# A change to a kernel

A Trainium2 kernel in Tile for eight cores. Each change is traced through the code before it is run; then its result is given, and at the end why.

## The inputs

From the reference program:

~~~python
D_MODEL = 1024
BATCH = 1
SEQ = 512
DEPTH = 1
DEC_BATCH = 1
DEC_SEQ = 1024
PAST_LEN = 128
D_MIX = D_MODEL
A_WIDTH = D_MIX // 2
B_WIDTH = D_MIX - A_WIDTH
CHUNK = 128
A_HEADS = 4
A_HEAD_DIM = A_WIDTH // A_HEADS
POOL_WINDOWS = (2, 4, 8, 16)
B_GROUPS = len(POOL_WINDOWS)
B_GROUP_DIM = B_WIDTH // B_GROUPS
N_GROUPS = 4
EXPERTS_PER_GROUP = 8
N_EXPERTS = N_GROUPS * EXPERTS_PER_GROUP
TOP_K = 2
D_EXPERT = D_MODEL // 2
ROW_BLOCK = 128
N_MOD = 6
LN_EPS = 1e-5
ALPHA = (2.0 * DEPTH) ** 0.25
BETA = (8.0 * DEPTH) ** -0.25
kernel_name = "hybrid_sgu_pool_hmoe_encoder"
_drawn_inputs = setup_float32
def setup_float32(seed: int = 0) -> dict:
    key = jax.random.key(0)
    ks = jax.random.split(key, 26)
    L = DEPTH
    def nrm(k, shape, s):
        return jax.random.normal(k, shape, jnp.float32) * s
    return {
        "x_prompt": nrm(ks[0], (BATCH, SEQ, D_MODEL), 1.0),
        "x_sample": nrm(ks[1], (DEC_BATCH, DEC_SEQ, D_MODEL), 1.0),
        "c_prompt": nrm(ks[2], (BATCH, D_MODEL), 1.0),
        "c_sample": nrm(ks[3], (DEC_BATCH, D_MODEL), 1.0),
        "w_ada": nrm(ks[4], (L, D_MODEL, N_MOD * D_MODEL), D_MODEL ** -0.5),
        "b_ada": nrm(ks[5], (L, N_MOD * D_MODEL), 0.02),
        "w_in": nrm(ks[6], (L, D_MODEL, 2 * A_WIDTH + B_WIDTH), D_MODEL ** -0.5),
        "v_norm_g": 1.0 + nrm(ks[7], (L, A_WIDTH), 0.02),
        "v_norm_b": nrm(ks[8], (L, A_WIDTH), 0.02),
        "w_spatial": nrm(ks[9], (L, A_HEADS, CHUNK, CHUNK), CHUNK ** -0.5),
        "b_spatial": 1.0 + nrm(ks[10], (L, A_HEADS, CHUNK), 0.1),
        "w_pool": nrm(ks[11], (L, B_GROUPS, B_GROUP_DIM, B_GROUP_DIM), B_GROUP_DIM ** -0.5),
        "pool_scale": 1.0 + nrm(ks[12], (L, B_WIDTH), 0.1),
        "w_out": nrm(ks[13], (L, D_MIX, D_MODEL), BETA * D_MIX ** -0.5),
        "ln1_g": 1.0 + nrm(ks[14], (L, D_MODEL), 0.02),
        "ln1_b": nrm(ks[15], (L, D_MODEL), 0.02),
        "w_route_group": nrm(ks[16], (L, D_MODEL, N_GROUPS), D_MODEL ** -0.5),
        "b_route_group": nrm(ks[17], (L, N_GROUPS), 0.01),
        "w_route_expert": nrm(ks[18], (L, D_MODEL, N_EXPERTS), D_MODEL ** -0.5),
        "b_route_expert": nrm(ks[19], (L, N_GROUPS, EXPERTS_PER_GROUP), 0.01),
        "w_gate_up": nrm(ks[20], (L, N_EXPERTS, D_MODEL, 2 * D_EXPERT), D_MODEL ** -0.5),
        "w_down": nrm(ks[21], (L, N_EXPERTS, D_EXPERT, D_MODEL), BETA * D_EXPERT ** -0.5),
        "ln2_g": 1.0 + nrm(ks[22], (L, D_MODEL), 0.02),
        "ln2_b": nrm(ks[23], (L, D_MODEL), 0.02),
    }
def setup_float32(seed=0):
    import zlib
    import numpy as np
    out = dict(_drawn_inputs(seed))
    spreads = {}
    factors = {'v_norm_g': 5.944,
     'v_norm_b': 8.0,
     'b_route_group': 20.694,
     'b_route_expert': 13.566,
     'ln2_g': 7.961,
     'ln2_b': 8.214,
     'b_spatial': 3.036,
     'pool_scale': 2.76}
    for name, (base, spread) in spreads.items():
        noise = np.random.default_rng([zlib.crc32(name.encode()), seed]).standard_normal(out[name].shape)
        drawn = base * np.exp(spread * noise) if base else spread * noise
        out[name] = __import__('jax').numpy.asarray(drawn.astype(out[name].dtype))
    for name, factor in factors.items():
        out[name] = (out[name] * factor).astype(out[name].dtype)
    return out
def setup_inputs():
    return {k: jnp.asarray(v).astype(jnp.bfloat16) for k, v in setup_float32(0).items()}
~~~

## The kernel

This version passes the check below. Parts that the changes do not touch are left out, as marked.

~~~python
import numpy as np
import ml_dtypes
import concourse.bass as bass
from concourse import mybir
from concourse.libnrt import get_dma_mask_from_physical, logical_to_physical_core_id
from concourse.replica_groups import CoreAddress
F32 = mybir.dt.float32
BF = mybir.dt.bfloat16
I32 = mybir.dt.int32
U32 = mybir.dt.uint32
U16 = mybir.dt.uint16
AF = mybir.ActivationFunctionType
OP = mybir.AluOpType
AX = mybir.AxisListType
ALPHA = 2.0 ** 0.25
EPS = 1e-5
GROUPS = [list(range(8))]
ALL = ("core_a", "core_b", "hbm")
WINDOWS = (2, 4, 8, 16)
CAP = 96
WMAX = 384
NPOS = 21
def input_shard_spec():
    return {}
# ... lines 25 to 71 left out
def kernel(tc, ins, outs):
    nc = tc.nc
    PE, ACT, DVE, POOL, SP = nc.tensor, nc.scalar, nc.vector, nc.gpsimd, nc.sync
# ... lines 75 to 85 left out
    recvb = nc.dram_tensor("recvb", [1536, 1024], BF)
    hrecv = nc.dram_tensor("hrecv", [1536, 1024], BF)
# ... lines 88 to 90 left out
    cp = es.enter_context(tc.tile_pool(name="cp", bufs=1))
    pp = es.enter_context(tc.tile_pool(name="pp", bufs=4, space=bass.MemoryType.PSUM))
    pt = es.enter_context(tc.tile_pool(name="pt", bufs=2, space=bass.MemoryType.PSUM))
    pst = es.enter_context(tc.tile_pool(name="pst", bufs=1, space=bass.MemoryType.PSUM))
    def mm(shape=(128, 512), dt=F32, name="mm"):
        return pp.tile(list(shape), dt, tag="mm", name=name)
    def tp(shape, dt, name="tp"):
        return pt.tile(list(shape), dt, tag="tp", name=name)
    def tt(eng, out, a, b, op):
        return eng.tensor_tensor(out=out, in0=a, in1=b, op=op)
    def after(inst, *earlier):
        for e in earlier:
            tc.add_manual_dep(inst.ins, e.ins.name, mybir.DependencyInfo(mybir.DependencyClass.NoSync, mybir.DependencyReason.DATA),
                              reason="queue order")
    def ts(eng, out, a, s1, s2, o0, o1=None):
        if o1 is None:
            return eng.tensor_scalar(out=out, in0=a, scalar1=s1, scalar2=None, op0=o0)
        else:
            return eng.tensor_scalar(out=out, in0=a, scalar1=s1, scalar2=s2, op0=o0, op1=o1)
    pid = nc.sync.partition_id()
    cf = cp.tile([128, 512], F32, name="cf")
    cb = cp.tile([128, 864], BF, name="cb")
    eid = cp.tile([128, 4], F32, name="eid")
    wgu = cp.tile([128, 24, 1024], BF, tag="wgu", name="wgu")
    wdn = cp.tile([128, 12, 1024], BF, name="wdn")
    wgu3 = cp.tile([128, 8, 1024], BF, name="wgu3")
    wdn3 = cp.tile([128, 4, 1024], BF, name="wdn3")
    modT = cp.tile([128, 2, 48], F32, name="modT")
    vecs = cp.tile([128, 24], F32, name="vecs")
    x1s = cp.tile([128, 1024], BF, name="x1s")
    x1p = cp.tile([64, 1024], BF, name="x1p")
    g2s = cp.tile([128, 1024], BF, name="g2s")
    g2p = cp.tile([128, 1024], BF, name="g2p")
    g2v = cp.tile([128, 2, 8], F32, name="g2v")
    wts = cp.tile([128, 2, 2], F32, name="wts")
    gidx = cp.tile([128, 2, 2], I32, name="gidx")
    idb = cb[:, 0:128]
    idf = cf[:, 0:128]
    epsT = cp.tile([128, 2], F32, name="epsT")
    DVE.memset(epsT[:, 0:1], EPS)
    DVE.memset(epsT[:, 1:2], EPS / (ALPHA * ALPHA))
    ebase = cp.tile([128, 4], F32, name="ebase")
    DVE.memset(ebase[:], float(np.e))
    mhalf = cp.tile([128, 2, 1], F32, name="mhalf")
    DVE.memset(mhalf[:], -0.5)
    junk = cp.tile([128, 2], F32, name="junk")
    def warm(k, *earlier):
        ps = mm(name="warm")
        for _ in range(k):
            after(PE.matmul(ps[:], lhsT=cb[:, 256:384], rhs=cb[:, 0:512], start=True, stop=True), *earlier)
    def mod(b, i, kt=None):
        return modT[:, b, 8 * i:8 * i + 8] if kt is None else modT[:, b, 8 * i + kt:8 * i + kt + 1]
    fp_cm = tc.tile_pool(name="fp", bufs=1)
    fp = fp_cm.__enter__()
    crow = fp.tile([16, 128], BF, name="crow")
    wada = wgu3
    bada = fp.tile([1, 768], BF, tag="up", name="bada")
    vrow = fp.tile([24, 128], BF, name="vrow")
# ... lines 149 to 155 left out
    win = cp.tile([128, 8, 1536], BF, tag="big", name="win")
    win_v = ins["w_in"][0].rearrange("(k p) n -> p k n", p=128)
    def load_win(i):
        SP.dma_start(out=win[:, :, 512 * i:512 * i + 512], in_=win_v[:, :, 512 * i:512 * i + 512])
    xA = fp.tile([128, 1024], BF, tag="dg0", name="xA")
    xB = fp.tile([128, 1024], BF, tag="dg1", name="xB")
    xC = fp.tile([32, 1024], BF, name="xC")
# ... lines 163 to 165 left out
    last = pid > 6
    def rng(v, hi):
        return nc.s_assert_within(v, 0, hi, skip_runtime_bounds_check_because="pid < 8 keeps the rows inside the tensor")
# ... lines 169 to 175 left out
    POOL.dma_start(out=vrow[0:4, :], in_=ins["v_norm_g"].rearrange("a (k c) -> (a k) c", c=128))
    POOL.dma_start(out=vrow[4:8, :], in_=ins["pool_scale"].rearrange("a (k c) -> (a k) c", c=128))
    POOL.dma_start(out=vrow[8:16, :], in_=ins["ln1_g"].rearrange("a (k c) -> (a k) c", c=128))
    POOL.dma_start(out=vrow[16:24, :], in_=ins["ln1_b"].rearrange("a (k c) -> (a k) c", c=128))
    POOL.dma_start(out=cf[:], in_=cf_d[:, :])
    wr = fp.tile([128, 8, 36], BF, name="wr")
    br = fp.tile([1, 36], BF, name="br")
    POOL.dma_start(out=br[:, 0:4], in_=ins["b_route_group"][:, :])
    POOL.dma_start(out=br[:, 4:36], in_=ins["b_route_expert"].rearrange("a g e -> a (g e)"))
    vnb = fp.tile([128, 512], BF, tag="vnb", name="vnb")
    bsA = fp.tile([1, 4, 192], BF, tag="bsA", name="bsA")
    POOL.dma_start(out=bsA[:, :, 64:192], in_=ins["b_spatial"][:, :, :])
    bb = fp.tile([128, 1544], BF, tag="bb", name="bb")
    b1 = bb[:, 0:768].rearrange("p (g t) -> p g t", g=4)
    b2 = bb[:, 768:1536].rearrange("p (g t) -> p g t", g=4)
    wsS = fp.tile([128, 4, 128], BF, tag="wsS", name="wsS")
    wsP = fp.tile([64, 4, 128], BF, tag="wsP", name="wsP")
    wpool = fp.tile([128, 4, 128], BF, name="wpool")
    ws_v = ins["w_spatial"][0].rearrange("h q p -> q h p")
    wsq = ws_v[bass.ds(par * 64, 64), :, :]
    def load_expert(j, parts=(0, 1, 2)):
        gu = wgu3[:, 0:8, :] if j == 3 else wgu[:, 8 * j:8 * j + 8, :]
        dn = wdn3[:, 0:4, :] if j == 3 else wdn[:, 4 * j:4 * j + 4, :]
        for q in parts:
            if q < 2:
                SP.dma_start(out=gu[:, 4 * q:4 * q + 4, :],
                             in_=ins["w_gate_up"][0][bass.ds(pid + 8 * j, 1), 512 * q:512 * q + 512, :].rearrange(
                                 "e (k p) n -> p (e k) n", p=128))
            else:
                SP.dma_start(out=dn, in_=ins["w_down"][0][bass.ds(pid + 8 * j, 1)].rearrange("e (k p) n -> p (e k) n", p=128))
    ACT.activation(out=junk[:, 0:1], in_=epsT[:, 0:1], func=AF.Silu)
    silc = fp.tile([16, 128], BF, name="silc")
    s_i = ACT.activation(out=silc[:], in_=crow[:], func=AF.Silu)
    after(ACT.activation(out=junk[:, 1:2], in_=epsT[:, 0:1], func=AF.Gelu_apprx_tanh), s_i)
    ct_ps = tp([128, 16], BF)
    PE.transpose(ct_ps[:], silc[:], idb[0:16, 0:16])
    cT = fp.tile([128, 16], BF, name="cT")
    DVE.tensor_copy(out=cT[:], in_=ct_ps[:])
    cTv = cT[:].rearrange("p (b k) -> p k b", b=2)
    adaS = [fp.tile([2, 256], F32, name="adaS1"), fp.tile([2, 512], F32, name="adaS2")]
    adaR = [fp.tile([32, 128], F32, name="adaR1"), fp.tile([64, 128], F32, name="adaR2")]
    def ada(part):
        c0, c1 = ((0, 256), (256, 768))[part]
        ps = mm((2, c1 - c0))
        PE.matmul(ps[:], lhsT=cb[0:1, 256:258], rhs=bada[:, c0:c1], start=True, stop=False)
        for kt in range(8):
            last_ada = PE.matmul(ps[:], lhsT=cTv[:, kt, :], rhs=wada[:, kt, c0:c1], start=False, stop=(kt == 7))
        DVE.tensor_copy(out=adaS[part][:], in_=ps[:])
        return last_ada
    def ada_send(part):
        with tc.collective(replica_groups=GROUPS, shared_outs=[adaR[part][:]], sems=1) as cc:
            inc = cc.remote_dma_broadcast_einops(
                adaR[part][:], adaS[part][:], remote_sem=cc.sems[0], repeat="R b (k c) -> S (R b k) c",
                sizes={"c": 128, "b": 2, "k": 2 + 2 * part})
            cc.wait_inc(cc.sems[0], inc, acquire=[adaR[part][:]])
    def ada_vectors(part, *earlier):
        k, n, o = ((2, 32, 0), (4, 64, 16))[part]
        m_ps = tp([128, n], F32)
        m_i = PE.transpose(m_ps[:], adaR[part][:], idf[0:n, 0:n])
        after(m_i, *earlier)
        DVE.tensor_copy(out=modT[:, :, o:o + 8 * k].rearrange("p b (r k) -> p r b k", r=8),
                        in_=m_ps[:].rearrange("p (r b k) -> p r b k", r=8, b=2))
        return m_i
    a_i = ada(0)
    wout = cp.tile([128, 8, 1024], BF, tag="wa", name="wout")
# ... lines 241 to 244 left out
        DVE.tensor_copy(out=cell, in_=adaS[0][0:1, 255:256])
# ... lines 246 to 260 left out
    xT = fp.tile([128, 8, 288], BF, tag="xT", name="xT")
    for (src, n, c0) in ((xA, 128, 0), (xB, 128, 160), (xC, 32, 128)):
        ps = mm([128, 8, n], BF, name="xps")
# ... lines 264 to 272 left out
    DVE.tensor_copy(out=vecs[:], in_=v_ps[:])
# ... lines 274 to 276 left out
    sc1 = fp.tile([128, 2, 8], F32, name="sc1")
    ts(DVE, sc1[:], modT[:, :, 8:16], 1.0, None, OP.add)
    hT = fp.tile([128, 8, 288], BF, tag="hT", name="hT")
# ... lines 280 to 286 left out
    def rsqrt(out, var, eps):
        n, k = var.shape[0], var.shape[1]
        tt(POOL, out, var, eps[0:n].unsqueeze(1).to_broadcast([n, k, 1]), OP.add)
        tt(POOL, out, out, mhalf[0:n, 0:k], OP.pow)
    vn = fp.tile([128, 2, 512], BF, name="vn")
    vg = fp.tile([128, 2, 512], F32, tag="vg", name="vg")
    st = fp.tile([128, 2, 6], F32, name="st")
    mv = fp.tile([128, 2, 2], F32, name="mv")
    sd = fp.tile([128, 2, 2], F32, name="sd")
    for t, (c0, c1) in enumerate(((0, 128), (160, 288))):
        ps = mm()
# ... lines 298 to 300 left out
        DVE.bn_stats(out=st[:, t, :], in_=vg[:, t, :])
        DVE.bn_aggr(out=mv[:, t, :], in_=st[:, t, :])
    zp = fp.tile([128, 2, 512], BF, name="zp")
    for t, (c0, c1) in enumerate(((64, 160), (160, 288))):
        ps = mm()
# ... lines 306 to 310 left out
    DVE.tensor_copy(out=wout[0:1, 0, 0:1], in_=adaS[1][0:1, 511:512])
# ... lines 312 to 319 left out
    wsT = fp.tile([128, 4, 192], BF, name="wsT")
    ps = tp([128, 4, 192], BF)
# ... lines 322 to 324 left out
    DVE.tensor_copy(out=wsT[:], in_=ps[:])
    Cc = fp.tile([128, 4, 192], F32, tag="Cc", name="Cc")
    for h2 in range(2):
        ps = mm((128, 2, 192))
# ... lines 329 to 333 left out
    DVE.tensor_copy(out=eid[:], in_=bb[:, 1536:1540])
    up = fp.tile([128, 2, 4, 192], BF, tag="up", name="up")
    uT, plT = up[:, 0], up[:, 1]
    mixT = fp.tile([128, 8, 192], BF, tag="mixT", name="mixT")
    def pool1(g2):
        ps = mm((128, 2, 192))
        for gg in range(2):
            g = 2 * g2 + gg
            PE.matmul(ps[:, gg, :], lhsT=zp[0:96, 0, 128 * g:128 * g + 128], rhs=b1[0:96, g, :], start=True, stop=False)
            PE.matmul(ps[:, gg, 64:192], lhsT=zp[:, 1, 128 * g:128 * g + 128], rhs=b2[:, g, 64:192], start=False, stop=True)
        ACT.copy(out=plT[:, 2 * g2:2 * g2 + 2, :], in_=ps[:])
    def pool2(g2):
        ps = mm((128, 2, 192))
        for gg in range(2):
            g = 2 * g2 + gg
            PE.matmul(ps[:, gg, :], lhsT=wpool[:, g, :], rhs=plT[:, g, :], start=True, stop=True)
        for gg in range(2):
            g = 2 * g2 + gg
            ACT.activation(out=mixT[:, 4 + g, :], in_=ps[:, gg, :], func=AF.Copy, scale=vecs[:, 4 + g:5 + g])
    sgt = []
    def gate1(h2):
        ps = mm((128, 2, 192))
        for hh in range(2):
            h = 2 * h2 + hh
            PE.matmul(ps[:, hh, 0:64], lhsT=vn[:, 0, 128 * h:128 * h + 128], rhs=wsT[:, h, 0:64], start=True, stop=True)
            PE.matmul(ps[:, hh, 64:192], lhsT=vn[:, 1, 128 * h:128 * h + 128], rhs=wsT[:, h, 64:192], start=True, stop=True)
        tmp = fp.tile([128, 2, 192], F32, tag="dg%d" % h2, name="sgt")
        for hh in range(2):
            h = 2 * h2 + hh
            DVE.scalar_tensor_tensor(out=tmp[:, hh, :], in0=ps[:, hh, :], scalar=vecs[:, h:h + 1], in1=Cc[:, h, :],
                                     op0=OP.mult, op1=OP.add)
        sgt.append(tmp)
    def u_mm(m):
        ps = mm((128, 224))
        for kt in range(8):
            u_i = PE.matmul(ps[:], lhsT=win[:, kt, 128 * m:128 * m + 128], rhs=hT[:, kt, 64:288], start=(kt == 0), stop=(kt == 7))
        ACT.activation(out=uT[:, m, 0:64], in_=ps[:, 0:64], func=AF.Gelu_apprx_tanh)
        ACT.activation(out=uT[:, m, 64:192], in_=ps[:, 96:224], func=AF.Gelu_apprx_tanh)
        return u_i
# ... lines 373 to 376 left out
    gA = fp.tile([128, 2, 8], F32, name="gA")
    ts(DVE, gA[:], modT[:, :, 16:24], 1.0 / ALPHA, None, OP.mult)
    AB = fp.tile([128, 2, 2, 8], F32, name="AB")
    sc2 = fp.tile([128, 2, 8], F32, name="sc2")
# ... lines 381 to 384 left out
    wq = fp.tile([128, 2, 8, 37], BF, name="wq")
    wc = fp.tile([128, 2, 8, 36], BF, name="wc")
# ... lines 387 to 399 left out
    late = cp.tile([128, 12, 1024], BF, tag="big", name="late")
# ... lines 401 to 404 left out
    def diag(i, b, slot, eng):
        dg = late[:, slot, :].rearrange("p (k c) -> p k c", c=128)
        src = AB[:, i, b] if i < 2 else g2v[:, b, :]
        return tt(eng, dg, idb.unsqueeze(1).to_broadcast([128, 8, 128]),
           src.unsqueeze(2).to_broadcast([128, 8, 128]), OP.mult)
    def rows(i, b, slot, *earlier):
        n = 128 if b or i == 2 else 64
        dst = ((Ar, Br, (g2p, g2s))[i])[b]
        for hf in range(2):
            ps = mm()
            PE.matmul(ps[0:n, :], lhsT=cb[:, 256:256 + n], rhs=late[:, slot, 512 * hf:512 * hf + 512], start=True, stop=True)
            if i == 2 and hf:
                DVE.tensor_copy(out=dst[0:n, 512:1024], in_=ps[0:n, :])
            else:
                after(ACT.copy(out=dst[0:n, 512 * hf:512 * hf + 512], in_=ps[0:n, :]), *earlier)
    for (i, b, slot, eng) in ((0, 1, 0, POOL), (1, 1, 1, POOL), (0, 0, 8, POOL), (1, 0, 9, POOL)):
        diag(i, b, slot, eng)
    csb = fp.tile([128, 2, 72], F32, name="csb")
    for b in range(2):
        ps = mm((128, 72))
        for kt in range(8):
            PE.matmul(ps[:, 0:36], lhsT=cb[:, 256:384], rhs=wq[:, b, kt, 0:36], start=(kt == 0), stop=(kt == 7))
        for kt in range(8):
            PE.matmul(ps[:, 36:72], lhsT=cb[:, 256:384], rhs=wc[:, b, kt, :], start=(kt == 0), stop=False)
        PE.matmul(ps[:, 36:72], lhsT=cb[0:1, 256:384], rhs=br[:, :], start=False, stop=True)
        DVE.tensor_copy(out=csb[:, b, :], in_=ps[:])
    yT = fp.tile([128, 8, 192], BF, tag="hT", name="yT")
    sq = fp.tile([128, 8, 192], BF, tag="sq", name="sq")
    lgp = [pst.tile([128, 256], F32, tag="lgP", name="lgP"), pst.tile([128, 256], F32, tag="lgS", name="lgS")]
    tiles = ((1, 64, 192), (0, 0, 64))
    def stats(m):
        for b, c0, c1 in tiles:
            PE.matmul(lgp[b][0:c1 - c0, 0:37], lhsT=yT[:, m, c0:c1], rhs=wq[:, b, m, :], start=(m == 0), stop=(m == 7))
    for m in range(8):
        ps = mm((128, 192))
        order = [4, 5, 6, 7, 0, 1, 2, 3]
        for i, kt in enumerate(order):
# ... lines 442 to 452 left out
    for b, c0, c1 in tiles:
        for m in range(8):
            l_i = PE.matmul(lgp[b][0:c1 - c0, 37:38], lhsT=sq[:, m, c0:c1], rhs=cb[:, 384:385], start=(m == 0), stop=(m == 7))
    nat = []
    for (n, c0) in ((128, 64), (64, 0)):
        ps = tp([n, 1024], BF)
        for kt in range(8):
            after(PE.transpose(ps[:, 128 * kt:128 * kt + 128], yT[:, kt, c0:c0 + n], idb), l_i)
        nat.append(ps)
    lg = cp.tile([128, 2, 40], F32, name="lg")
    sv = fp.tile([128, 2, 4], F32, name="sv")
    DVE.memset(lg[64:128, 1, :], 0.0)
    DVE.memset(sv[64:128, 1, :], 1.0)
    for t, n in enumerate((128, 64)):
        DVE.tensor_copy(out=lg[0:n, t, 0:38], in_=lgp[1 - t][0:n, 0:38])
    tt(DVE, sv[:, :, 0:1], lg[:, :, 36:37], lg[:, :, 36:37], OP.mult)
    tt(DVE, sv[:, :, 0:1], lg[:, :, 37:38], sv[:, :, 0:1], OP.subtract)
    ts(DVE, sv[:, :, 0:1], sv[:, :, 0:1], 0.0, None, OP.max)
    ACT.activation(out=sv[:, :, 1], in_=sv[:, :, 0], func=AF.Sqrt, bias=epsT[:, 1:2])
    DVE.reciprocal(out=sv[:, :, 1], in_=sv[:, :, 1])
# ... lines 473 to 481 left out
        DVE.scalar_tensor_tensor(out=lg[0:n, t, 0:36], in0=csb[0:n, b, 0:36], scalar=sv[0:n, t, 2:3], in1=lg[0:n, t, 0:36],
                                 op0=OP.mult, op1=OP.add)
        DVE.scalar_tensor_tensor(out=lg[0:n, t, 0:36], in0=lg[0:n, t, 0:36], scalar=sv[0:n, t, 1:2], in1=csb[0:n, b, 36:72],
                                 op0=OP.mult, op1=OP.add)
    gm = cp.tile([128, 2, 1], F32, name="gm")
    gs = fp.tile([128, 2, 4], F32, name="gs")
    m1 = fp.tile([128, 2, 1], F32, name="m1")
    DVE.tensor_reduce(out=gm[:], in_=lg[:, :, 0:4], axis=AX.X, op=OP.max)
    tt(DVE, gs[:], lg[:, :, 0:4], gm[:].to_broadcast([128, 2, 4]), OP.is_equal)
    tt(DVE, gs[:], gs[:], cf[:, 277:281].unsqueeze(1).to_broadcast([128, 2, 4]), OP.mult)
    DVE.tensor_reduce(out=m1[:], in_=gs[:], axis=AX.X, op=OP.max)
    tt(DVE, gs[:], gs[:], m1[:].to_broadcast([128, 2, 4]), OP.is_equal)
    ts(DVE, gs[:], gs[:], -1.0, 1e30, OP.add, OP.mult)
    el = fp.tile([128, 2, 4, 8], F32, name="el")
    tt(DVE, el[:], lg[:, :, 4:36].rearrange("p t (g e) -> p t g e", g=4),
       gs[:].unsqueeze(3).to_broadcast([128, 2, 4, 8]), OP.add)
    mx = cp.tile([128, 2, 8], F32, name="mx")
    ix = cp.tile([128, 2, 8], U32, name="ix")
    rt = fp.tile([128, 2, 2], F32, name="rt")
# ... lines 501 to 503 left out
        DVE.max(out=mx[:, t, :], in_=e_t)
        DVE.max_index(out=ix[:, t, :], in_max=mx[:, t, :], in_values=e_t)
    DVE.tensor_copy(out=rt[:, 0, :], in_=ix[:, 0, 0:2])
    rt_i = DVE.tensor_copy(out=rt[0:64, 1, :], in_=ix[0:64, 1, 0:2])
    ps = tp([4, 128], F32)
    PE.transpose(ps[:], rt[:].rearrange("p t v -> p (t v)"), idf)
    rtT = fp.tile([4, 128], F32, tag="wsS", name="rtT")
    rtT_i = DVE.tensor_copy(out=rtT[:], in_=ps[:])
    rtR = fp.tile([32, 128], F32, name="rtR")
# ... lines 513 to 518 left out
    after(DVE.tensor_copy(out=h2n[1][0:1, 0:1], in_=h2n[0][0:1, 0:1]), h_i)
    tt(POOL, h2n[1], xn[1], Ar[0], OP.mult)
    h_i = tt(POOL, h2n[1], h2n[1], Br[0], OP.add)
    ge = cp.tile([128, 2, 4], F32, name="ge")
    den = cp.tile([128, 2, 2], F32, name="den")
# ... lines 524 to 536 left out
    ps = tp([128, 32], F32)
    PE.transpose(ps[:], rtR[:], idf[0:32, 0:32])
    info = cp.tile([128, 32], F32, name="info")
    DVE.tensor_copy(out=info[:], in_=ps[:])
    M12 = fp.tile([128, 32, 4], F32, name="M12")
    tt(DVE, M12[:], info[:].unsqueeze(2).to_broadcast([128, 32, 4]), eid[:].unsqueeze(1).to_broadcast([128, 32, 4]), OP.is_equal)
    Mb = fp.tile([128, 4, 16], BF, name="Mb")
# ... lines 544 to 546 left out
    Cu = fp.tile([128, 4, 16], BF, name="Cu")
    Cf = Cu[:].rearrange("p j t -> p (j t)")
    DVE.tensor_tensor_scan(out=Cf, data0=cf[:, 136:200], data1=Mf, initial=0.0, op0=OP.mult, op1=OP.add)
# ... lines 550 to 555 left out
    ovc = fp.tile([128, 4, 9], F32, name="ovc")
    xt = fp.tile([128, 4], F32, name="xt")
    xi = cp.tile([128, 4], F32, name="xi")
    dj = fp.tile([128, 4], F32, name="dj")
    tt(DVE, ovc[:], nps[:].unsqueeze(2).to_broadcast([128, 4, 9]), cf[:, 268:277].unsqueeze(1).to_broadcast([128, 4, 9]), OP.is_gt)
    DVE.tensor_reduce(out=xt[:], in_=ovc[:], axis=AX.X, op=OP.add)
    DVE.tensor_tensor_scan(out=xi[:], data0=cf[:, 137:141], data1=xt[:], initial=0.0, op0=OP.mult, op1=OP.add)
    tt(DVE, dj[:], xi[:], xt[:], OP.subtract)
    DVE.scalar_tensor_tensor(out=dj[:], in0=dj[:], scalar=128.0, in1=cf[:, 264:268], op0=OP.mult, op1=OP.add)
    ad = fp.tile([128, 2, 4, 16], F32, tag="Cc", name="ad")
    tt(DVE, ad[:, 0], rkv, cf[:, 200:264].rearrange("p (j t) -> p j t", t=16), OP.add)
    DVE.scalar_tensor_tensor(out=ad[:, 1], in0=rkv, scalar=float(WMAX), in1=dj[:].unsqueeze(2).to_broadcast([128, 4, 16]),
                             op0=OP.is_ge, op1=OP.mult)
    tt(DVE, ad[:, 0], ad[:, 0], ad[:, 1], OP.add)
    tt(DVE, ad[:, 0], ad[:, 0], Mb[:], OP.mult)
    tk = fp.tile([128, 16], F32, name="tk")
    DVE.tensor_reduce(out=tk[:], in_=ad[:, 0].rearrange("p j t -> p t j"), axis=AX.X, op=OP.add)
    posi = fp.tile([128, 3, 16], I32, name="posi")
    posb = fp.tile([128, 2, 16], BF, name="posb")
    ts(DVE, posi[:, 2, :], tk[:], -1.0, None, OP.add)
    DVE.tensor_scalar(out=posi[:, 0, :], in0=posi[:, 2, :], scalar1=127, scalar2=None, op0=OP.bitwise_and)
    DVE.tensor_scalar(out=posi[:, 1, :], in0=posi[:, 2, :], scalar1=7, scalar2=None, op0=OP.arith_shift_right)
    DVE.tensor_copy(out=posb[:], in_=posi[:, 0:2, :])
    iob = cb[:, 512:640]
    ohs = late[:, 8:10, :].rearrange("p a (b c) -> p (a b) c", c=128)
    ohb = fp.tile([128, 16, NPOS], BF, tag="bb", name="ohb")
    tt(DVE, ohb[:], iob[:, 0:NPOS].unsqueeze(1).to_broadcast([128, 16, NPOS]),
       posb[:, 1, :].unsqueeze(2).to_broadcast([128, 16, NPOS]), OP.is_equal)
    DVE.tensor_copy(out=tk[:], in_=posi[:, 0, :])
    Mc = fp.tile([128, 16], BF, name="Mc")
    with nc.allow_low_precision("counts up to 4"):
        DVE.tensor_reduce(out=Mc[:], in_=Mb[:].rearrange("p j t -> p t j"), axis=AX.X, op=OP.add)
# ... lines 588 to 591 left out
    vals = fp.tile([128, 16, 3], BF, name="vals")
    POOL.tensor_copy(out=vals[:], in_=cb[:, 768:816].rearrange("p (t v) -> p t v", v=3))
    ts(DVE, vals[:, :, 2], rk2[:], 1.0, None, OP.add)
    R2 = fp.tile([128, 16, 3, NPOS], BF, tag="vg", name="R2")
# ... lines 596 to 613 left out
    rq = cp.tile([128, 4, NPOS], F32, name="rq")
    DVE.tensor_copy(out=rq[:, 0:3, :], in_=rp[:])
    warm(13, rp_last)
    gidf = cp.tile([128, NPOS], F32, name="gidf")
    tokx = cp.tile([128, NPOS], I32, name="tokx")
    tt(DVE, tokx[:], rq[:, 0, :], rq[:, 1, :], OP.add)
    tt(DVE, gidf[:], rq[:, 0, :], rq[:, 1, :], OP.add)
    xr8 = cp.tile([128, 8, 1024], BF, tag="wa", name="xr8")
    xslot = [xr8[:, p, :] for p in range(8)] + [late[:, p, :] for p in (0, 1, 5, 7)]
    def gather(idx_ap, src, xr, *earlier):
        g_i = POOL.indirect_dma_start(out=xr, out_offset=None, in_=src[:, :],
                                in_offset=bass.IndirectOffsetOnAxis(ap=idx_ap.bitcast(U32), axis=0),
                                bounds_check=1535, oob_is_err=False)
        after(g_i, *earlier)
        return xr
    xrs = [gather(tokx[:, p:p + 1], hrecv, xslot[p]) for p in range(9)]
    c_i = POOL.tensor_copy(out=wgu[0:1, 16, 0:1], in_=xr8[0:1, 5, 0:1])
    POOL.tensor_copy(out=wgu[0:1, 20, 0:1], in_=xr8[0:1, 5, 0:1])
    xrs += [gather(tokx[:, p:p + 1], hrecv, xslot[p], c_i) for p in range(9, 12)]
    POOL.tensor_copy(out=wgu3[0:1, 0, 0:1], in_=xr8[0:1, 7, 0:1])
    POOL.tensor_copy(out=ln1r[0:1, :, 0], in_=xr8[0:1, 6:8, 0])
    gate_i = POOL.tensor_copy(out=ln2r[0:1, :, 0], in_=xr8[0:1, 6:8, 0])
    wf = cp.tile([1, 4, 5], F32, name="wf")
    njs = cp.tile([1, 4], F32, name="njs")
    DVE.scalar_tensor_tensor(out=njs[:], in0=gidf[0:1, 0:4], scalar=0.0, in1=nps[0:1, :], op0=OP.mult, op1=OP.add)
# ... lines 639 to 643 left out
    wid = cp.tile([1, 4, 5], I32, name="wid")
    DVE.tensor_copy(out=wid[:], in_=wf[:])
    rsum = cp.tile([128, NPOS], F32, name="rsum")
    neg = cp.tile([128, NPOS], F32, name="neg")
# ... lines 648 to 658 left out
    ridx = cp.tile([128, NPOS], I32, name="ridx")
# ... lines 660 to 666 left out
    novf = cp.tile([1, 10], F32, name="novf")
    novc = cp.tile([1, 9, 3], F32, name="novc")
    tt(DVE, novc[:], cf[0:1, 281:290].unsqueeze(2).to_broadcast([1, 9, 3]),
       xi[0:1, 0:3].unsqueeze(1).to_broadcast([1, 9, 3]), OP.is_ge)
    DVE.tensor_reduce(out=novf[:, 1:10], in_=novc[:], axis=AX.X, op=OP.add)
    DVE.tensor_copy(out=novf[:, 0:1], in_=xi[0:1, 3:4])
    novi = cp.tile([1, 10], I32, name="novi")
    DVE.tensor_copy(out=novi[:], in_=novf[:])
    fp_cm.__exit__(None, None, None)
    bp = es.enter_context(tc.tile_pool(name="bp", bufs=1))
    ET = mybir.EngineType
    ENGS = [ET.PE, ET.Activation, ET.DVE]
    gi = bp.tile([128, 2, 2], I32, name="gi")
    gf = bp.tile([128, 2, 2], F32, name="gf")
    eqo = bp.tile([128, 2, 2, 8], F32, name="eqo")
    Mo = bp.tile([128, 2, 8], BF, name="Mo")
    rko = bp.tile([128, 2, 2, 1], F32, name="rko")
    gidp = bp.tile([128, 1], I32, name="gidp")
    wtp = bp.tile([128, 1], F32, name="wtp")
    c7 = bp.tile([128, 32], I32, name="c7")
    c7f = bp.tile([128, 32], F32, name="c7f")
    vld = bp.tile([128, 32], BF, name="vld")
    c8 = bp.tile([128, 32, 8], BF, name="c8")
    cnt = bp.tile([1, 8, 8], F32, name="cnt")
    cmx = bp.tile([1, 1], F32, name="cmx")
    cmi = bp.tile([1, 1], I32, name="cmi")
    def widths(j, *earlier):
        loads, vals = nc.values_load_multi_w_load_instructions(
            wid[0:1, j, :], engines=ENGS, min_val=1, max_val=512,
            skip_runtime_bounds_check_because="computed with max 1, min 384 and as 1 or 512")
        if earlier:
            after(loads[2], *earlier)
        rng_ = lambda v, hi: nc.s_assert_within(v, 1, hi, skip_runtime_bounds_check_because="computed within these bounds")
        w, d1, d2, t1, t2 = (rng_(v, hi) for v, hi in zip(vals, (WMAX, 512, 512, 128, 128)))
        regs = []
        for eng in (PE, ACT, DVE):
            shp = {"w": [(1, w)], "d1": [(1, d1)], "d2": [(1, d2)]}
            if eng is PE:
                shp.update({"t1": [(1, t1)], "t2": [(1, t2)]})
            else:
                for b, t in ((1, t1), (2, t2)):
                    shp["s%d" % b] = [(128, 4), (1, t)]
                    shp["x%d" % b] = [(384, 4), (1, t)]
            rs = {k: eng.shape_register(7 * j + i) for i, k in enumerate(shp)}
            ks = list(shp)
            for part in ((ks[:4], ks[4:]) if eng is PE else (ks[:3], ks[3:])):
                eng.move_shape([rs[k] for k in part], [shp[k] for k in part])
            regs.append(rs)
        return regs
    shapes = [widths(j) for j in range(2)]
    class Block:
        def __init__(self, xr, rows, gu_w, dn_w, sh):
            self.xr, self.rows, self.gu_w, self.dn_w, self.sh = xr, rows, gu_w, dn_w, sh
            self.n = len(xr)
        def sz(self, ap, e, i):
            return ap if self.sh is None or i not in self.sh[e] else ap.shape_from_register(self.sh[e][i])
    def b_tr(blk, *earlier):
        blk.xg = bp.tile([128, 8, 384], BF, tag="xg", bufs=2, name="xg")
        for b in range(blk.n):
            xps = (tp([128, 4, 128], BF), pst.tile([128, 4, 128], BF, tag=("lgP", "lgS")[ntr[0] % 2], name="xps"))
            ntr[0] += 1
            for kt in (0, 4, 1, 5, 2, 6, 3, 7):
                after(PE.matmul(blk.sz(xps[kt // 4][:, kt % 4, :], 0, "t%d" % b), lhsT=blk.xr[b][:, 128 * kt:128 * kt + 128],
                                rhs=blk.sz(idb, 0, "t%d" % b), start=True, stop=True, is_transpose=True), *earlier)
            for e, eng, k0 in ((1, ACT, 0), (2, DVE, 4)):
                dst, src = blk.xg[:, k0:k0 + 4, 128 * b:128 * b + 128], xps[k0 // 4][:]
                dst, src = blk.sz(dst, e, "x%d" % b), blk.sz(src, e, "s%d" % b)
                if eng is DVE:
                    DVE.tensor_copy(out=dst, in_=src)
                elif blk.sh is None or b == 0:
                    ACT.copy(out=dst, in_=src)
                else:
                    ACT.activation(out=dst, in_=src, func=AF.Copy)
    def b_gu(blk, middle=None):
        W = 128 * blk.n
        su = sus[nblk[0] % 2]
        nblk[0] += 1
        blk.aT = bp.tile([128, 4, 384], BF, tag="aT", bufs=2, name="aT")
        for m in range(4):
            gps, ups = mm((128, W), name="gps"), mm((128, W), name="ups")
            for o, ps in ((0, gps), (512, ups)):
                for kt in range(8):
                    blk.mm = PE.matmul(blk.sz(ps[:], 0, "w"), lhsT=blk.gu_w(kt, o + 128 * m), rhs=blk.sz(blk.xg[:, kt, 0:W], 0, "w"),
                              start=(kt == 0), stop=(kt == 7))
            ACT.activation(out=blk.sz(su[:, 0, m, 0:W], 1, "w"), in_=blk.sz(gps[:], 1, "w"), func=AF.Silu)
            DVE.tensor_copy(out=blk.sz(su[:, 1, m, 0:W], 2, "w"), in_=blk.sz(ups[:], 2, "w"))
            blk.mul = tt(DVE, blk.aT[:, m, 0:W], su[:, 0, m, 0:W], su[:, 1, m, 0:W], OP.mult)
            if m == 1 and middle is not None:
                middle()
    def b_dn(blk):
        for b in reversed(range(blk.n)):
            yb = ybs[nyb[0] % 6]
            nyb[0] += 1
            for hf in range(2):
                ps = mm(name="yps")
                for k in range(4):
                    PE.matmul(blk.sz(ps[:], 0, "d%d" % b), lhsT=blk.aT[:, k, 128 * b:128 * b + 128],
                              rhs=blk.sz(blk.dn_w(k, 512 * hf), 0, "d%d" % b), start=(k == 0), stop=(k == 3))
                if hf == 0:
                    ACT.activation(out=blk.sz(yb[:, 0:512], 1, "d%d" % b), in_=blk.sz(ps[:], 1, "d%d" % b), func=AF.Copy)
                else:
                    blk.last = DVE.tensor_copy(out=blk.sz(yb[:, 512:1024], 2, "d%d" % b), in_=blk.sz(ps[:], 2, "d%d" % b))
            sc = POOL.indirect_dma_start(out=sendb[:, :], out_offset=bass.IndirectOffsetOnAxis(ap=blk.rows[b].bitcast(U32), axis=0),
                                         in_=yb[:], in_offset=None, bounds_check=1535, oob_is_err=False)
            if blk.sh is not None:
                for prev in scs:
                    tc.declare_no_dep(sc.ins, prev.ins, reason="return rows of distinct slots are distinct")
                scs.append(sc)
    sus, ybs, nyb, nblk, scs, ntr = [], [], [0], [0], [], [0]
    for i in range(2):
        su = bp.tile([128, 2, 4, 384], BF, name="su%d" % i)
        if i == 0:
            after(ACT.activation(out=su[:, 0], in_=cb[:, 256:257].unsqueeze(2).to_broadcast([128, 4, 384]), func=AF.Copy, scale=0.0), silu_i)
            after(DVE.memset(su[:, 1].rearrange("p b c -> p (b c)").bitcast(F32), 0.0), ridx_i)
        else:
            after(POOL.memset(su[:].rearrange("p a b c -> p (a b c)").bitcast(F32), 0.0), gate_i)
        sus.append(su)
    for i in range(6):
        yb = bp.tile([128, 1024], BF, name="yb%d" % i)
        fence = POOL.memset(yb[:].bitcast(F32), 0.0)
        after(fence, gate_i)
        ybs.append(yb)
    dgw = bp.tile([128, 2, 128], BF, name="dgw")
    dgp = bp.tile([128, 64], BF, name="dgp")
    ts(DVE, g2v[:], modT[:, :, 40:48], 1.0 / ALPHA, None, OP.mult)
    for b, slot in ((0, 4), (1, 6)):
        after(diag(2, b, slot, POOL), fence)
    def static_block(j):
        return Block(xrs[3 * j:3 * j + 3], [ridx[:, p:p + 1] for p in range(3 * j, 3 * j + 3)],
                     lambda kt, c: (wgu3[:, kt, c:c + 128] if j == 3 else wgu[:, 8 * j + kt, c:c + 128]),
                     lambda k, c: (wdn3[:, k, c:c + 512] if j == 3 else wdn[:, 4 * j + k, c:c + 512]), shapes[j])
    blocks = []
    def own_a():
        after(DVE.tensor_reduce(out=den[:, :, 0:1], in_=ge[:], axis=AX.X, op=OP.add), blocks[0].mul)
        after(ts(DVE, wts[:, :, 0:1], den[:, :, 1:2], 1.0, None, OP.add), blocks[0].mul)
        tt(DVE, wts[:, :, 0:1], wts[:, :, 0:1], den[:, :, 0:1], OP.mult)
        DVE.reciprocal(out=wts[:, :, 0:1], in_=wts[:, :, 0:1])
        tt(DVE, wts[:, :, 1:2], wts[:, :, 0:1], den[:, :, 1:2], OP.mult)
        after(DVE.tensor_copy(out=gi[:], in_=ix[:, :, 0:2]), blocks[0].mul)
        DVE.tensor_scalar(out=gi[:], in0=gi[:], scalar1=7, scalar2=None, op0=OP.bitwise_and)
        DVE.tensor_copy(out=gf[:], in_=gi[:])
        tt(DVE, eqo[:], gf[:].unsqueeze(3).to_broadcast([128, 2, 2, 8]),
           cf[:, 128:136].unsqueeze(1).unsqueeze(1).to_broadcast([128, 2, 2, 8]), OP.is_equal)
        tt(DVE, Mo[:], eqo[:, :, 0, :], eqo[:, :, 1, :], OP.add)
        after(DVE.tensor_copy(out=c7f[:], in_=info[:]), blocks[0].mul)
        ts(DVE, vld[:], c7f[:], 64.0, None, OP.is_lt)
        DVE.tensor_copy(out=c7[:], in_=c7f[:])
        DVE.tensor_scalar(out=c7[:], in0=c7[:], scalar1=7, scalar2=None, op0=OP.bitwise_and)
        DVE.tensor_copy(out=c7f[:], in_=c7[:])
        tt(DVE, c8[:], c7f[:].unsqueeze(2).to_broadcast([128, 32, 8]), cf[:, 128:136].unsqueeze(1).to_broadcast([128, 32, 8]), OP.is_equal)
        tt(DVE, c8[:], c8[:], vld[:].unsqueeze(2).to_broadcast([128, 32, 8]), OP.mult)
        for v in range(2):
            after(tt(POOL, dgw[:, v, :], idb, wts[:, 0, v:v + 1].to_broadcast([128, 128]), OP.mult), fence)
    def own_b():
        ps = tp([128, 2, 8], F32)
        PE.matmul(ps[:, 0, :], lhsT=cb[:, 128:256], rhs=Mo[:, 0, :], start=True, stop=True)
        PE.matmul(ps[:, 1, :], lhsT=cb[:, 128:256], rhs=Mo[:, 1, :], start=True, stop=False)
        PE.matmul(ps[:, 1, :], lhsT=cb[:, 256:384], rhs=Mo[:, 0, :], start=False, stop=True)
        tt(DVE, eqo[:], eqo[:], ps[:].unsqueeze(2).to_broadcast([128, 2, 2, 8]), OP.mult)
        DVE.tensor_reduce(out=rko[:], in_=eqo[:], axis=AX.X, op=OP.add)
        ro = rko[:].rearrange("p t v a -> p t (v a)")
        ts(DVE, gf[:], gf[:], float(CAP), None, OP.mult)
        tt(DVE, gf[:], gf[:], ro, OP.add)
        ts(DVE, ro, ro, float(CAP), float(8 * CAP - CAP), OP.is_ge, OP.mult)
        tt(DVE, gf[:], gf[:], ro, OP.add)
        DVE.tensor_copy(out=gidx[:], in_=gf[:])
        for v in range(2):
            SP.dma_start(out=gidp[64 * v:64 * v + 64, :], in_=gidx[0:64, 1, v:v + 1])
            SP.dma_start(out=wtp[64 * v:64 * v + 64, :], in_=wts[0:64, 1, v:v + 1])
        cn = mm((1, 256))
        PE.matmul(cn[:], lhsT=cb[:, 256:257], rhs=c8[:].rearrange("p a b -> p (a b)"), start=True, stop=True)
        DVE.tensor_reduce(out=cnt[:], in_=cn[:].rearrange("p (r v c) -> p r c v", r=8, v=4), axis=AX.X, op=OP.add)
        DVE.tensor_reduce(out=cmx[:], in_=cnt[:].rearrange("p a b -> p (a b)"), axis=AX.X, op=OP.max)
        DVE.tensor_copy(out=cmi[:], in_=cmx[:])
    def next_tr(j):
        if j < 4:
            if j >= 2:
                shapes.append(widths(j, blocks[j - 2].mul))
            blocks.append(static_block(j))
            b_tr(blocks[j], *[b.mm for b in blocks[-2:-1]])
    next_tr(0)
    b_gu(blocks[0], lambda: next_tr(1))
    nov = nc.values_load(novi[0:1, 0:1], min_val=0, max_val=9)
    hcopy = nc.dram_tensor("hcopy", [1536, 1024], BF)
    with tc.If(nov > 0):
        SP.dma_start(out=hcopy[:, :], in_=hrecv[:, :])
    own_a()
    b_gu(blocks[1], lambda: next_tr(2))
    own_b()
    b_dn(blocks[0])
    b_dn(blocks[1])
    b_gu(blocks[2], lambda: next_tr(3))
    b_gu(blocks[3])
    big = nc.values_load(cmi[0:1, 0:1], min_val=0, max_val=192)
    b_dn(blocks[2])
    after(tt(DVE, dgp[:], idb[:, 0:64], idb[:, 64:128], OP.add), blocks[3].mul)
    tt(DVE, dgp[:], dgp[:], wtp[:].to_broadcast([128, 64]), OP.mult)
    b_dn(blocks[3])
    with tc.For_i(0, nov, 1) as b:
        e = nc.values_load(novi[0:1, bass.ds(b + 1, 1)], engines=[mybir.EngineType.SP], min_val=0, max_val=3)
        ib = bp.tile([128, 1], I32, name="ib")
        rb = bp.tile([128, 1], I32, name="rb")
        DVE.tensor_copy(out=ib[:], in_=tokx[:, bass.ds(b + 12, 1)])
        DVE.tensor_copy(out=rb[:], in_=ridx[:, bass.ds(b + 12, 1)])
        SP.dma_start(out=wgu3[:], in_=ins["w_gate_up"][0][bass.ds(e * 8 + pid, 1)].rearrange("e (k p) n -> p (e k) n", p=128))
        SP.dma_start(out=wdn3[:], in_=ins["w_down"][0][bass.ds(e * 8 + pid, 1)].rearrange("e (k p) n -> p (e k) n", p=128))
        xl = bp.tile([128, 1024], BF, name="xl")
        blk = Block([gather(ib[:], hcopy, xl[:])], [rb[:]], lambda kt, c: wgu3[:, kt, c:c + 128],
                    lambda k, c: wdn3[:, k, c:c + 512], None)
        b_tr(blk)
        b_gu(blk)
        b_dn(blk)
    fin_t = cp.tile([128, 16640], BF, tag="wgu", name="fin")
    fin = fin_t[:, 0:16384].rearrange("p (q r f) -> p q r f", q=2, r=8)
# ... lines 881 to 884 left out
    def give_back(lo, hi, sem):
        inc = cc.remote_dma_broadcast_einops(
            recvb[lo:hi, :], sendb[lo:hi, :], remote_sem=sem, rearrange="R (S a) c -> S (R a) c", sizes={"a": CAP})
        cc.wait_inc(sem, inc, acquire=[recvb[lo:hi, :]])
    give_back(0, 8 * CAP, cc.sems[5])
    with tc.If(big > CAP):
        give_back(8 * CAP, 16 * CAP, cc.sems[7])
    lo8 = cp.tile([128, 8, 1024], BF, tag="wa", name="lo8")
    outS = bp.tile([128, 1024], BF, name="outS")
    outP = bp.tile([64, 1024], BF, name="outP")
    for t, dst, n in ((1, x1p, 64), (0, x1s, 128)):
        for k in range(2):
            after(tt(DVE, dst[:], (xn[t], dst[:])[k], ln1r[0:n, k, :], (OP.mult, OP.add)[k]), blocks[3].last)
    rows(2, 0, 4)
    rows(2, 1, 6)
    warm(20)
    work = ((1, 64, x1p, outP), (0, 128, x1s, outS))
    gathers = ((gidp[:, 0:1], 4), (gidx[:, 0, 0:1], 0), (gidx[:, 0, 1:2], 1))
    for idx, slot in gathers:
        POOL.indirect_dma_start(out=lo8[:, slot, :], out_offset=None, in_=recvb[:, :],
                                in_offset=bass.IndirectOffsetOnAxis(ap=idx.bitcast(U32), axis=0),
                                bounds_check=1535, oob_is_err=False)
    ACT.activation(out=junk[:, 0:1], in_=lo8[:, 4, 0:1], func=AF.Sqrt, scale=0.0, bias=epsT[:, 0:1])
    s2 = bp.tile([128, 2, 2, 6], F32, name="s2")
    m2 = bp.tile([128, 2, 4], F32, name="m2")
    pairs = {t: [mm(), mm()] for t in (1, 0)}
    for (t, n, x1, dst) in work:
        for hf in range(2):
            PE.matmul(pairs[t][hf][0:n, :], lhsT=idb[0:n, 0:n], rhs=x1[:, 512 * hf:512 * hf + 512], start=True, stop=False)
    def add_y(t, n, slot, g2, w, stop):
        y = lo8[:, slot, :]
        inst = tt(DVE, y, y, g2[:], OP.mult)
        for hf in range(2):
            PE.matmul(pairs[t][hf][0:n, :], lhsT=w, rhs=lo8[:, slot, 512 * hf:512 * hf + 512], start=False, stop=stop)
        return inst
    def bn(t, n, hf):
        return DVE.bn_stats(out=s2[0:n, t, hf, :], in_=pairs[t][hf][0:n, :])
    def aggr(t, n):
        inst = DVE.bn_aggr(out=m2[0:n, t, 0:2], in_=s2[0:n, t, :, :].rearrange("p a b -> p (a b)"))
        ACT.activation(out=m2[0:n, t, 3:4], in_=m2[0:n, t, 1:2], func=AF.Sqrt, bias=epsT[0:n, 1:2])
        return inst
    def recip(t, n):
        return DVE.reciprocal(out=m2[0:n, t, 3:4], in_=m2[0:n, t, 3:4])
    def scale(t, n):
        inst = DVE.scalar_tensor_tensor(out=m2[0:n, t, 2:3], in0=m2[0:n, t, 0:1], scalar=-1.0, in1=m2[0:n, t, 3:4],
                                 op0=OP.mult, op1=OP.mult)
        for hf in range(2):
            ACT.activation(out=lo8[0:n, 4 * t + 2, 512 * hf:512 * hf + 512], in_=pairs[t][hf][0:n, :], func=AF.Identity,
                           scale=m2[0:n, t, 3:4], bias=m2[0:n, t, 2:3])
        return inst
    def gain(t, n, dst, hf, k):
        h = slice(512 * hf, 512 * hf + 512)
        nf = lo8[0:n, 4 * t + 2, h]
        return tt(DVE, dst[:, h] if k else nf, nf, ln2r[0:n, k, h], (OP.mult, OP.add)[k])
    steps = [lambda: add_y(1, 64, 4, g2p, dgp[:], True), lambda: add_y(0, 128, 0, g2s, dgw[:, 0, :], False),
             lambda: bn(1, 64, 0), lambda: bn(1, 64, 1), lambda: aggr(1, 64),
# ... lines 941 to 971 left out
~~~

## The check

Each version is built for the chip and then run in the instruction-level simulator with its race detector on. The run must end, and the outputs must be finite and agree with the reference within bounds. A version can fail by a data race, a semaphore race, a deadlock, NaN or inf, wrong values, a read of memory that it has not written, or a refusal by the build. The simulator fills memory that was never written with NaN and refuses most reads of bytes that still belong to an earlier tile. Tile gives a tile its slot at its first write; tiles of one tag take their slots in the order in which the code first writes them, while other ready work may be reordered; a deadlock over slots is found when the kernel is built. The race detector takes semaphore waits and drains, with what follows from them, as order. Queue order serves between TensorE's matmuls and transposes, except in the row-tile case below; on another engine it does not order a compute instruction's write after an earlier compute instruction's read, whatever the distance. It also counts as data races, when nothing orders them, two engines on one PSUM bank and 32-partition quadrant, reads included; two matmuls from different row tiles of one tiling mode into one bank and quadrant; and two Pool instructions in which different Q7 cores both read or both write the same 16 partitions, the cores being counted from each operand's start partition. A wait on an engine's compute instruction covers its earlier compute instructions. Most reads of SBUF or PSUM bytes last written under another tensor's name are refused, padding included.

## Change 1, to the kernel above

~~~diff
--- before.py
+++ after.py
@@ -430,7 +430,7 @@
         DVE.tensor_copy(out=csb[:, b, :], in_=ps[:])
     yT = fp.tile([128, 8, 192], BF, tag="hT", name="yT")
     sq = fp.tile([128, 8, 192], BF, tag="sq", name="sq")
-    lgp = [pst.tile([128, 256], F32, tag="lgP", name="lgP"), pst.tile([128, 256], F32, tag="lgS", name="lgS")]
+    lgp = [pst.tile([128, 512], F32, tag="lgP", name="lgP"), pst.tile([128, 512], F32, tag="lgS", name="lgS")]
     tiles = ((1, 64, 192), (0, 0, 64))
     def stats(m):
         for b, c0, c1 in tiles:
@@ -720,9 +720,10 @@
             self.n = len(xr)
         def sz(self, ap, e, i):
             return ap if self.sh is None or i not in self.sh[e] else ap.shape_from_register(self.sh[e][i])
-    def b_tr(blk, *earlier):
-        blk.xg = bp.tile([128, 8, 384], BF, tag="xg", bufs=2, name="xg")
-        for b in range(blk.n):
+    def b_tr(blk, parts=None, earlier=()):
+        if parts is None or 0 in parts:
+            blk.xg = bp.tile([128, 8, 384], BF, tag="xg", bufs=2, name="xg")
+        for b in range(blk.n) if parts is None else parts:
             xps = (tp([128, 4, 128], BF), pst.tile([128, 4, 128], BF, tag=("lgP", "lgS")[ntr[0] % 2], name="xps"))
             ntr[0] += 1
             for kt in (0, 4, 1, 5, 2, 6, 3, 7):
@@ -751,23 +752,30 @@
             ACT.activation(out=blk.sz(su[:, 0, m, 0:W], 1, "w"), in_=blk.sz(gps[:], 1, "w"), func=AF.Silu)
             DVE.tensor_copy(out=blk.sz(su[:, 1, m, 0:W], 2, "w"), in_=blk.sz(ups[:], 2, "w"))
             blk.mul = tt(DVE, blk.aT[:, m, 0:W], su[:, 0, m, 0:W], su[:, 1, m, 0:W], OP.mult)
-            if m == 1 and middle is not None:
-                middle()
-    def b_dn(blk):
+            if m < 3 and middle is not None:
+                middle(m, blk.mm)
+    def b_dn(blk, middle=None):
         for b in reversed(range(blk.n)):
-            yb = ybs[nyb[0] % 6]
+            yb = ybs[nyb[0] % 12]
             nyb[0] += 1
             for hf in range(2):
-                ps = mm(name="yps")
+                if blk.sh is None or b == 0:
+                    ps = mm(name="yps")
+                elif b == 1:
+                    ps = pst.tile([128, 512], F32, tag=("lgP", "lgS")[hf], name="yps")
+                else:
+                    ps = tp([128, 512], F32, name="yps")
                 for k in range(4):
-                    PE.matmul(blk.sz(ps[:], 0, "d%d" % b), lhsT=blk.aT[:, k, 128 * b:128 * b + 128],
+                    blk.mm = PE.matmul(blk.sz(ps[:], 0, "d%d" % b), lhsT=blk.aT[:, k, 128 * b:128 * b + 128],
                               rhs=blk.sz(blk.dn_w(k, 512 * hf), 0, "d%d" % b), start=(k == 0), stop=(k == 3))
                 if hf == 0:
                     ACT.activation(out=blk.sz(yb[:, 0:512], 1, "d%d" % b), in_=blk.sz(ps[:], 1, "d%d" % b), func=AF.Copy)
                 else:
                     blk.last = DVE.tensor_copy(out=blk.sz(yb[:, 512:1024], 2, "d%d" % b), in_=blk.sz(ps[:], 2, "d%d" % b))
+            if middle is not None:
+                middle(blk.n - 1 - b, blk.mm)
             sc = POOL.indirect_dma_start(out=sendb[:, :], out_offset=bass.IndirectOffsetOnAxis(ap=blk.rows[b].bitcast(U32), axis=0),
-                                         in_=yb[:], in_offset=None, bounds_check=1535, oob_is_err=False)
+                                         in_=yb, in_offset=None, bounds_check=1535, oob_is_err=False)
             if blk.sh is not None:
                 for prev in scs:
                     tc.declare_no_dep(sc.ins, prev.ins, reason="return rows of distinct slots are distinct")
@@ -781,11 +789,8 @@
         else:
             after(POOL.memset(su[:].rearrange("p a b c -> p (a b c)").bitcast(F32), 0.0), gate_i)
         sus.append(su)
-    for i in range(6):
-        yb = bp.tile([128, 1024], BF, name="yb%d" % i)
-        fence = POOL.memset(yb[:].bitcast(F32), 0.0)
-        after(fence, gate_i)
-        ybs.append(yb)
+    fence = gate_i
+    ybs = [wgu[:, i, :] for i in range(12)]
     dgw = bp.tile([128, 2, 128], BF, name="dgw")
     dgp = bp.tile([128, 64], BF, name="dgp")
     ts(DVE, g2v[:], modT[:, :, 40:48], 1.0 / ALPHA, None, OP.mult)
@@ -838,30 +843,31 @@
         DVE.tensor_reduce(out=cnt[:], in_=cn[:].rearrange("p (r v c) -> p r c v", r=8, v=4), axis=AX.X, op=OP.add)
         DVE.tensor_reduce(out=cmx[:], in_=cnt[:].rearrange("p a b -> p (a b)"), axis=AX.X, op=OP.max)
         DVE.tensor_copy(out=cmi[:], in_=cmx[:])
-    def next_tr(j):
-        if j < 4:
+    def next_tr(j, b, earlier):
+        if b == 0:
             if j >= 2:
                 shapes.append(widths(j, blocks[j - 2].mul))
             blocks.append(static_block(j))
-            b_tr(blocks[j], *[b.mm for b in blocks[-2:-1]])
-    next_tr(0)
-    b_gu(blocks[0], lambda: next_tr(1))
+        b_tr(blocks[j], (b,), (earlier,))
+    blocks.append(static_block(0))
+    b_tr(blocks[0])
+    b_gu(blocks[0], lambda b, e: next_tr(1, b, e))
     nov = nc.values_load(novi[0:1, 0:1], min_val=0, max_val=9)
     hcopy = nc.dram_tensor("hcopy", [1536, 1024], BF)
     with tc.If(nov > 0):
         SP.dma_start(out=hcopy[:, :], in_=hrecv[:, :])
     own_a()
-    b_gu(blocks[1], lambda: next_tr(2))
-    own_b()
+    b_gu(blocks[1], lambda b, e: next_tr(2, b, e))
     b_dn(blocks[0])
-    b_dn(blocks[1])
-    b_gu(blocks[2], lambda: next_tr(3))
+    b_dn(blocks[1], lambda b, e: next_tr(3, b, e))
+    b_gu(blocks[2])
     b_gu(blocks[3])
-    big = nc.values_load(cmi[0:1, 0:1], min_val=0, max_val=192)
     b_dn(blocks[2])
     after(tt(DVE, dgp[:], idb[:, 0:64], idb[:, 64:128], OP.add), blocks[3].mul)
     tt(DVE, dgp[:], dgp[:], wtp[:].to_broadcast([128, 64]), OP.mult)
     b_dn(blocks[3])
+    own_b()
+    big = nc.values_load(cmi[0:1, 0:1], min_val=0, max_val=192)
     with tc.For_i(0, nov, 1) as b:
         e = nc.values_load(novi[0:1, bass.ds(b + 1, 1)], engines=[mybir.EngineType.SP], min_val=0, max_val=3)
         ib = bp.tile([128, 1], I32, name="ib")
~~~

### Trace

1. The diff, hunk by hunk.
 - `lgp` tiles grow from 256 to 512 fp32 columns (pool `pst`, tags `lgP` and `lgS`).
 - `b_tr` gains `parts` and a tuple `earlier`; `xg` is created only at part 0.
 - `b_gu` calls `middle(m, blk.mm)` for m = 0, 1, 2.
 - `b_dn` takes its PSUM from `mm`, `pst` or `tp` by `b`, uses 12 `yb` buffers, records `blk.mm`, and calls `middle`. The scatter's source becomes `yb`.
 - Six zeroed `yb` tiles go; `ybs` becomes `wgu[:, 0..11, :]`, and `fence` becomes `gate_i`.
 - `next_tr` is rewritten for single parts. Block 3's transposes move into `b_dn(blocks[1])`. `own_b()` and the load of `big` move behind `b_dn(blocks[3])`.

2. PSUM size. 512 fp32 are 2 KiB, one bank. The pools hold 4 (`pp`) + 2 (`pt`) + 2 (`pst`, two tags with one buffer) = 8 banks, and PSUM tiles are padded to a bank, so the old 256-column tiles already took one each. The Trainium skill's PSUM page gives 8 banks of 2 KiB per partition, so the total is exactly full, without growth.

3. Does part-wise `b_tr` visit each part once and in order? In `b_gu(blocks[0])`, m = 0, 1, 2 give `next_tr(1, 0..2, e)`; m = 3 gives none. Part 0 appends `blocks[1]` and creates `xg`; parts 1 and 2 reuse `blk.xg`. `b_gu(blocks[1])` does the same for block 2, with `widths(2, blocks[0].mul)` at m = 0, and `blocks[0].mul` is set by then. In `b_dn(blocks[1])`, b = 2, 1, 0 gives `blk.n - 1 - b` = 0, 1, 2, so block 3 exists before part 1. `shapes[3]` is appended before `static_block(3)` reads it. The call `b_tr(blk)` in the overflow loop takes all parts. The indices agree.

4. Can the slots deadlock? `xg` has two buffers. Block 2's needs block 0's released, whose last readers are the matmuls of `b_gu(blocks[0])`, traced earlier. Block 3's needs block 1's, read last in `b_gu(blocks[1])`, which precedes `b_dn(blocks[1])`. `aT` of block 2 needs `b_dn(blocks[0])`, also earlier. For `pst`, in `b_dn(blocks[1])`: b = 2 takes two `tp` tiles, then part 0 takes one `tp` and one `pst`; b = 1 takes `lgP` and `lgS`, then part 1 one of each; b = 0 takes two `mm` tiles. Every holder is evacuated by ACT or DVE copies traced before the next user. The manual edges of the transposes point to an earlier PE matmul. No cycle appears.

5. Do the new `yb` buffers overwrite live weights? Blocks 0 to 3 use slots 2..0 in each group: 0-2, 3-5, 6-8, 9-11. Slots 0-7 hold expert j = 0, read last in `b_gu(blocks[0])`; slots 8-11 hold j = 1, read last in `b_gu(blocks[1])`. Slots 0-5 are first written in `b_dn(blocks[0])` and `b_dn(blocks[1])`, after both reads in program order; slots 6-11 later still. Access is through one tile, `wgu`, so WAR edges are tracked. The overflow loop has `nyb` = 12, slot 0 again, whose earlier scatter is a tracked reader. Block 2's weights in 16-23 are not touched.

6. Without the memset, what does the scatter read when `d%d` is 1? Columns beyond the first of each half hold old weights: finite, written under the same name `wgu`. Whether such a slot's `ridx` is out of bounds depends on omitted lines 648 to 658 and 660; where a row is 1536 or above, `bounds_check=1535` drops it. Operand `yb` is already an AP of [128, 1024], so dropping `[:]` is legal. `fin` with tag `wgu` waits for the release of `wgu`, scatters included.

7. What did the removed memsets order? `fence` held back `diag(2, ...)` and the `dgw` products behind `gate_i`. They now hang on `gate_i` directly. `late` slots 4 and 6 are not in `xslot`, which uses 0, 1, 5, 7, so no gathered rows are hit.

8. Moving `own_b()`: which bytes does it produce, and who reads them? It writes `eqo`, `rko`, `gf`, `gidx`, `gidp`, `wtp`, `cnt`, `cmx`, `cmi`. `gidx` and `gidp` are read by the final gathers, behind the move. `cmi` is read by the `big` load, moved along with it. `wtp` remains: it is written by `SP.dma_start(out=wtp[64 * v:64 * v + 64, :], in_=wts[0:64, 1, v:v + 1])` for v = 0, 1, covering partitions 0-63 and 64-127.

9. Where is `wtp` read? The line is `tt(DVE, dgp[:], dgp[:], wtp[:].to_broadcast([128, 64]), OP.mult)`, between `b_dn(blocks[2])` and `b_dn(blocks[3])`. The after-order is: `b_dn(blocks[2])`, the `dgp` add, the `dgp` multiply with `wtp`, `b_dn(blocks[3])`, `own_b()`. Before the change `own_b()` stood ahead of `b_dn(blocks[0])`, so both DMAs preceded the read. Now the read comes first in the trace.

10. Could another line write `wtp` first, or the scheduler swap the two? `wtp = bp.tile([128, 1], F32, name="wtp")` is created after `fp` is closed. From there to the multiply every line is printed, and the only writers are the two DMAs. Dependencies follow program order, so the later DMAs are a WAR against the multiply and cannot be hoisted before it as its producers. The multiply therefore consumes 128 values that nobody has written under that name. `bp` is opened after `fp` is released, so its bytes may be unwritten or hold an `fp` tile's data; either counts as an invalid read.

11. Does the value matter further on? `dgp` is `w` in `add_y(1, 64, 4, g2p, dgp[:], True)`, the prompt output. An unchecked read would put NaN or garbage there, but the read itself comes first. The `wts` values are ready from `own_a`; only the transfer into `wtp` is late.

12. Weighing. The PSUM sharing, the parts, the slots and the `yb` reuse close on printed lines; step 6 is left open in part by omitted lines. The `wtp` read before its first write holds on every schedule and does not depend on data or on the overflow branch. The expectation is a refusal of a read of unwritten or foreign bytes at the `dgp` multiply; NaN in the prompt output, or a builder complaint over a tile with no slot, are weaker alternatives.

Verdict before the run: it reads memory that it has not written, or goes out of bounds (chance of passing: 3 in 100).

### Result

The version read memory that it had not written, or went out of bounds.

~~~text
concourse.bass_interp.WorkerFailure: Worker process crashed during simulation: 1 (exit code 1), 2 (exit code 1), 3 (exit code 1), 4 (exit code 1), 5 (exit code 1), 6 (exit code 1), 7 (exit code 1), 8 (exit code 1)
Worker 1 raised RuntimeError: Attempt to read data for sbuf tensor wtp_984 (id: 120) accessed memory that's potentially conflicting with
- up_394 (line 335, id: 59)
(The other workers' errors are in this exception's `raised`, and on stderr.)
~~~

## Trying a fix

Steps 8 to 10 found it: `wtp_984` in the message is the tile that the `dgp` multiply reads before `own_b()` fills it, and `up_394` (line 335) is the earlier owner of those bytes. The multiply must follow `own_b()`, whose late place the change intended.

~~~diff
--- before.py
+++ after.py
@@ -865,7 +865,7 @@
     b_dn(blocks[2])
     after(tt(DVE, dgp[:], idb[:, 0:64], idb[:, 64:128], OP.add), blocks[3].mul)
-    tt(DVE, dgp[:], dgp[:], wtp[:].to_broadcast([128, 64]), OP.mult)
     b_dn(blocks[3])
     own_b()
+    tt(DVE, dgp[:], dgp[:], wtp[:].to_broadcast([128, 64]), OP.mult)
     big = nc.values_load(cmi[0:1, 0:1], min_val=0, max_val=192)
     with tc.For_i(0, nov, 1) as b:
~~~

Both DMAs into `wtp` now precede the multiply, so Tile makes it wait for them, and the first reader of the finished `dgp` is still the later `add_y`. No tile or PSUM buffer is added. The remaining risk is a second fault hidden behind the crash, in the scatters from `wgu` or the shared PSUM tags; steps 4 and 5 hold for both, so passing is likely. Chance of passing: 87 in 100.

The patched version passed the check.

The pass confirms that `wtp` was the only fault the check finds in this version; the patched version was not run on a chip. The patch cures the fault: the multiply now depends on both DMAs. It gives up the multiply's place ahead of `b_dn(blocks[3])`.

## Why change 1 failed

Dependencies follow program order: a write traced after a read cannot feed it. The check adds the refusal of bytes last written under another tensor's name, which decides the outcome here, because `bp` is opened after `fp_cm.__exit__(None, None, None)` and reuses `fp` space. The kernel before the change called `own_b()` ahead of `b_dn(blocks[0])`, so both DMAs came before the multiply.

A chip would be harmed too (not run): the code feeds leftover bytes into `dgp`, the matmul weight of the prompt output, so that output would be wrong.

The trace in hindsight. The forecast was right, and by the real cause. Steps 8 to 10 decided it, and they hold.

In step 5 the slice `wgu[:, 8 * j:8 * j + 8, :]` bears out that slots 0-7 hold expert j = 0 and that slots 8-11 belong to j = 1. That step's order "2..0" is wrong: `nyb[0] += 1` makes each block take its three slots upwards, and it is `b` that runs from 2 to 0. The ranges it gives are right.

Step 6 leaned partly on left-out lines for `ridx`, as it said. The result settles step 10's doubt between unwritten bytes and an `fp` tile's data in favour of the latter. The patched version keeps the `yb` reuse, the part-wise transposes and the shared PSUM tags, so those stand in the simulator.

To carry over. When a block of code is moved later in a Tile kernel, list every tile it writes and check that each reader left behind still comes, in program order, after every write whose value it needs.
